# A change to a kernel

A Trainium2 kernel in raw Bass. Each change is traced through the code before it is run; then its result is given, and at the end why.

## The inputs

From the reference program:

~~~python
D_MODEL = 1024
BATCH = 1
SEQ = 128
DEPTH = 1
DEC_BATCH = 1
DEC_SEQ = 512
PAST_LEN = 256
GRID_W = 64
N_HEADS = 8
HEAD_DIM = 64
V_HEAD_DIM = 2 * HEAD_DIM
Q_WIDTH = N_HEADS * 2 * HEAD_DIM
ATTN_WIDTH = N_HEADS * V_HEAD_DIM
ROPE_AXIS_DIM = HEAD_DIM // 2
ROPE_BASE = 10000.0
Q_BLOCK = 128
CHUNK = 128
GMLP_WIDTH = D_MODEL
N_GMLP_GROUPS = 8
GMLP_GROUP_DIM = GMLP_WIDTH // N_GMLP_GROUPS
N_EXPERTS = 16
EC_CAPACITY_FACTOR = 2
D_EXPERT = 2048
IN_WIDTH = 2 * Q_WIDTH + ATTN_WIDTH + 2 * GMLP_WIDTH + 2 * D_MODEL
EPS = 1e-6
kernel_name = "hybrid_diffattn_gmlp_ecmoe_prefix_step"
_drawn_inputs = setup_inputs
def setup_inputs(seed: int = 0) -> dict:
    key = jax.random.key(seed)
    ks = jax.random.split(key, 32)
    f32 = jnp.float32
    nrm = lambda k, shape, s: jax.random.normal(k, shape, f32) * s
    D = D_MODEL
    return {
        'x_prompt': nrm(ks[0], (BATCH, SEQ, D), 1.0),
        'x_sample': nrm(ks[1], (DEC_BATCH, DEC_SEQ, D), 1.0),
        'cache_k': nrm(ks[2], (DEC_BATCH, DEPTH, PAST_LEN, N_HEADS, 2, HEAD_DIM), 1.0),
        'cache_v': nrm(ks[3], (DEC_BATCH, DEPTH, PAST_LEN, N_HEADS, V_HEAD_DIM), 1.0),
        'c': nrm(ks[4], (DEC_BATCH, D), 1.0),
        'c_ctx': nrm(ks[5], (D,), 1.0),
        'w_ada': nrm(ks[6], (DEPTH, D, 6 * D), D ** -0.5),
        'b_ada': nrm(ks[7], (DEPTH, 6 * D), 0.02),
        'norm1_g': 1.0 + nrm(ks[8], (DEPTH, D), 0.02),
        'norm2_g': 1.0 + nrm(ks[9], (DEPTH, D), 0.02),
        'w_in': nrm(ks[10], (DEPTH, D, IN_WIDTH), D ** -0.5),
        'q_norm_g': 1.0 + nrm(ks[11], (DEPTH, HEAD_DIM), 0.02),
        'k_norm_g': 1.0 + nrm(ks[12], (DEPTH, HEAD_DIM), 0.02),
        'lambda_q1': nrm(ks[13], (DEPTH, HEAD_DIM), 0.1),
        'lambda_k1': nrm(ks[14], (DEPTH, HEAD_DIM), 0.1),
        'lambda_q2': nrm(ks[15], (DEPTH, HEAD_DIM), 0.1),
        'lambda_k2': nrm(ks[16], (DEPTH, HEAD_DIM), 0.1),
        'subln_g': 1.0 + nrm(ks[17], (DEPTH, V_HEAD_DIM), 0.02),
        'gmlp_ln_g': 1.0 + nrm(ks[18], (DEPTH, GMLP_WIDTH), 0.02),
        'gmlp_ln_b': nrm(ks[19], (DEPTH, GMLP_WIDTH), 0.02),
        'w_spatial': nrm(ks[20], (DEPTH, N_GMLP_GROUPS, CHUNK, CHUNK), CHUNK ** -0.5),
        'b_spatial': 1.0 + nrm(ks[21], (DEPTH, N_GMLP_GROUPS, CHUNK), 0.02),
        'w_out': nrm(ks[22], (DEPTH, D, D), D ** -0.5),
        'w_router': nrm(ks[23], (DEPTH, D, N_EXPERTS), D ** -0.5),
        'w_gate_e': nrm(ks[24], (DEPTH, N_EXPERTS, D, D_EXPERT), D ** -0.5),
        'w_up_e': nrm(ks[25], (DEPTH, N_EXPERTS, D, D_EXPERT), D ** -0.5),
        'w_down_e': nrm(ks[26], (DEPTH, N_EXPERTS, D_EXPERT, D), D_EXPERT ** -0.5),
    }
def setup_inputs(seed=0):
    import zlib
    import numpy as np
    out = dict(_drawn_inputs(seed))
    spreads = {}
    factors = {'norm1_g': 3.367,
     'norm2_g': 2.952,
     'q_norm_g': 8.0,
     'k_norm_g': 3.112,
     'lambda_q1': 4.781,
     'lambda_k1': 5.044,
     'lambda_q2': 4.768,
     'lambda_k2': 4.994,
     'subln_g': 3.882,
     'gmlp_ln_g': 5.567,
     'gmlp_ln_b': 5.296,
     'b_spatial': 4.607}
    for name, (base, spread) in spreads.items():
        noise = np.random.default_rng([zlib.crc32(name.encode()), seed]).standard_normal(out[name].shape)
        drawn = base * np.exp(spread * noise) if base else spread * noise
        out[name] = __import__('jax').numpy.asarray(drawn.astype(out[name].dtype))
    for name, factor in factors.items():
        out[name] = (out[name] * factor).astype(out[name].dtype)
    return out
~~~

## The kernel

This version passes the check below. Parts that the changes do not touch are left out, as marked.

~~~python
from contextlib import ExitStack
import numpy as np
import concourse.bass as bass
from concourse import mybir
F32 = mybir.dt.float32
F32R = mybir.dt.float32r
U32 = mybir.dt.uint32
ALU = mybir.AluOpType
ACT = mybir.ActivationFunctionType
AX = mybir.AxisListType
P = 128
D = 1024
KT = D // P
LAT = 512
CTX = 128
NL = LAT // P
NT = NL + CTX // P
TOK = LAT + CTX
# ... lines 19 to 21 left out
HD = 64
VD = 128
G = 8
E = 16
FE = 2048
CAP_L = 2 * LAT // E
CAP_C = 2 * CTX // E
CAP = CAP_L + CAP_C
# ... lines 30 to 32 left out
CW = 512
CK = 4
# ... lines 35 to 37 left out
NR = 6
NP = 3
# ... lines 40 to 49 left out
EC = 24
# ... lines 51 to 60 left out
    before = [m for m in range(n) if RAW_SLOT[m] == RAW_SLOT[n]]
# ... lines 62 to 74 left out
    before = [m for m in SPLIT[:SPLIT_AT[n]] if split_slot(m) == split_slot(n)]
# ... lines 76 to 98 left out
NSTAGE = 3
# ... lines 100 to 140 left out
        return 6
    return 4 if TRANSPOSED[n][0] == "a" else 6 + (gates_of(QK_UNIT[of_kind(n, "qk")]) + 1) % 2
# ... lines 143 to 148 stand in the diff
NEX = len(EXPERT_SLOT)
ORDER = [NL] + list(range(NL))
PLACE = {t: p for p, t in enumerate(ORDER)}
def second_halves():
    first = ORDER[0]
    steps = [("C", 0), ("N", first, 0), ("W", first, 1), ("X", first, 0), ("X", ORDER[1], 0), ("N", first, 1), ("R", first)]
    for p in range(1, NT):
        t, before = ORDER[p], ORDER[p - 1]
        steps += [("X", before, 1)]
        steps += {2: [("A", 1)], 3: [("F", 0)]}.get(p, [])
        steps += [("S", before), ("N", t, 0)]
        steps += [("W", t, 1), ("L", before), ("N", t, 1)]
        if p < NT - 1:
            steps += [("P", before), ("R", t), ("X", ORDER[p + 1], 0)]
# ... lines 163 to 169 stand in the diff
BEFORE.update({("X", ORDER[p - 1], 1): ("W", ORDER[p], 1) for p in range(1, NT)})
SQUARES = [step[1:] for step in STEPS if step[0] == "N"]
# ... lines 172 to 174 left out
LG_PLACE = [0, 2, 1, 3, 4]
GROUP = [range(NL), range(NL, NT)]
# ... lines 177 to 183 stand in the diff
    return "act" if act else "dve", sum(1 for p in P2[:n + 1] if (p[0] == "X") == act)
def constants():
    half = HD // 4
    inv = np.float32(10000.0) ** (-np.arange(half, dtype=np.float32) / np.float32(half))
    row = np.repeat(np.arange(LAT // GRID_W, dtype=np.float32), GRID_W)[:, None] * inv
    col = np.tile(np.arange(GRID_W, dtype=np.float32), LAT // GRID_W)[:, None] * inv
# ... lines 190 to 194 left out
    sin[:LAT] = np.sin(ang) * sign
    rope = np.stack([a.reshape(NT, P, HD).transpose(1, 0, 2) for a in (cos, sin)], axis=1)
    ident = np.eye(P, dtype=np.float32)
    hilo = np.zeros((P, 2), np.float32)
    for strip in range(4):
        hilo[32 * strip:32 * strip + 2] = np.eye(2, dtype=np.float32)
# ... lines 201 to 207 stand in the diff
    q_d, k_d, v_d = (scratch(n, [TOK, D]) for n in ("q_scr", "k_scr", "v_scr"))
    xn_d = scratch("xn_scr", [TOK, D])
    gate_d = scratch("gate_scr", [2, 2, D])
    w_ada = A["w_ada"].rearrange("z k n -> (z k) n")
    w_in = A["w_in"].rearrange("z k n -> (z k) n")
    w_out = A["w_out"].rearrange("z k n -> (z k) n")
# ... lines 214 to 217 left out
    x_c = A["x_prompt"].rearrange("b p d -> p b d")
    ck = A["cache_k"].rearrange("b z (t p) h s d -> p (b z t) h (s d)", p=P)
    cv = A["cache_v"].rearrange("b z (t p) h d -> p (b z t) h d", p=P)
    out_k = O_k.rearrange("b z p h s d -> p (b z h s d)")
    out_v = O_v.rearrange("b z p h d -> p (b z h d)")
    y_l = O_ys.rearrange("b (t p) d -> p (b t) d", p=P)
# ... lines 224 to 229 stand in the diff
        kind, j = BLOCKS[n // 2]
        w = {"ada": w_ada, "wo": w_out}.get(kind, w_in)
        c = (COLUMN.get(kind, 0) + j) * CW
# ... lines 233 to 240 left out
    end = nc.sbuf_usable_end // 32 * 32
    at = [base]
    def place(name, shape, dt=F32, offset=None):
        size = 4 * int(np.prod(shape[1:]))
        o = at[0] if offset is None else offset
        assert o + size <= end, (name, o + size - end)
        if offset is None:
            at[0] += (size + 31) // 32 * 32
        return nc.alloc_sbuf_tensor_at(name, list(shape), dt, offset=o)
# ... lines 250 to 257 left out
    ident = place("ident_sb", [P, P])
# ... lines 259 to 264 left out
    rstd = place("rstd", [P, 40])
    newton = place("newton", [P, 40])
# ... lines 267 to 272 stand in the diff
    wspT = place("wspT", [P, G, P])
    bstat = place("bstat", [P, NT, 2, 6])
    mv = place("mv", [P, NT, 2])
    hilo = place("hilo_sb", [P, 2])
    pick = place("pick_sb", [P, 12, 2])
# ... lines 278 to 282 left out
    WORK = at[0]
# ... lines 284 to 333 left out
    x2 = place("x2", [P, NT, D], offset=WORK)
    xw = place("xw", [P, 2 * CW], offset=WORK + 4 * NT * D)
    p_sq = place("p_sq", [P, D], offset=WORK + 4 * NT * D + 4 * D)
    xn = [place(f"xn{i}", [P, D], offset=WORK + 8 * NT * D + 4 * D * i) for i in range(2)]
# ... lines 338 to 344 left out
    others = place("others", [P, E])
    older = place("older", [P, E])
    chosen = place("chosen", [P, E])
    assert at[0] <= KEEP + 4 * (5 * NT + 2 * NPAST) * P
    at[0] = KEEP + 4 * (5 * NT + 2 * NPAST) * P + 8 * D
    gate_l = place("gate_l", [2 * E, 2 * CAP_L])
    idx_ul = place("idx_ul", [2 * E, CAP_L], U32)
    idx_fl = place("idx_fl", [2 * E, 2 * CAP_L])
    gate_r = place("gate_r", [2 * E, 2 * CAP_L])
    idx_rl = place("idx_rl", [2 * E, 2 * CAP_L])
# ... lines 355 to 384 stand in the diff
    bank_all = nc.alloc_psum_tensor("banks", [P, 8, CW], F32)
    def bank(i):
        return bank_all[:, i, :]
    with ctx:
        def sem(name):
            return ctx.enter_context(nc.semaphore(name))
        def sems(names):
            return [sem(n) for n in names.split()]
        raw_in = [sem(f"raw_in{i}") for i in range(NRAWE + NOWN)]
        hi_done, lo_done, chunk_read = sems("hi_done lo_done chunk_read")
        dve_self, pool_self = sems("dve_self pool_self")
        rows_in, const_in, lam_in, wsp_in, ln_in, wr_in = sems("rows_in const_in lam_in wsp_in ln_in wr_in")
        x_load = [sem(f"x_load{t}") for t in range(NT)]
        rowsT_done, cols_ready, cond_ready, lam_sums, lam_exps = sems("rowsT_done cols_ready cond_ready lam_sums lam_exps")
        var_ready, log_ready, root_done = sems("var_ready log_ready root_done")
        ssum_ready, xn_ready, amp_ready, h_hi_ready, h_ready, k_hi, k_lo = sems("ssum_ready xn_ready amp_ready h_hi_ready h_ready k_hi k_lo")
        ada_done, m4_ready, conv_done, conv_ready = sems("ada_done m4_ready conv_done conv_ready")
        grow_out = [sem(f"grow_out{i}") for i in range(2)]
        piece_done, piece_out_act, piece_out_dve = sems("piece_done piece_out_act piece_out_dve")
        tab_ready, wspT_done, wspT_ready = sems("tab_ready wspT_done wspT_ready")
        sq_free, rstd_ready, swp_ready, qk_ready = sems("sq_free rstd_ready swp_ready qk_ready")
        qk_out = [sem(f"qk_out{i}") for i in range(2)]
        stage_out = [sem(f"stage_out{i}") for i in range(NSTAGE)]
        stage_mul, zn_pre, zn_ready = sems("stage_mul zn_pre zn_ready")
        qk_in, v_in = sem("qk_in"), [sem(f"v_in{i}") for i in range(2)]
        half_done, gate_out, gate_mul = sems("half_done gate_out gate_mul")
        tr_done, qk_hi = sems("tr_done qk_hi")
        tr_emptied = {"qk": sem("qk_lo"), "a": sem("aT_ready")}
        sc_done, max_done, exp_done = ([sem(f"{n}{i}") for i in range(2)] for n in ("sc_done", "max_done", "exp_done"))
        a_done, pv_done, o_ready, osq_ready, og_ready = sems("a_done pv_done o_ready osq_ready og_ready")
        merged, mhi_ready, gate1_in, x2_first, x2_ready, x2_sq, xn2_ready, x2_out = sems("merged mhi_ready gate1_in x2_first x2_ready x2_sq xn2_ready x2_out")
        xn_out = [sem(f"xn_out{i}") for i in range(2)]
        x2_in = [sem(f"x2_in{t}") for t in range(NT)]
        p2_done, p2_emptied, p2_out_act, rstd2_ready, wrs_ready, ones_ready = sems("p2_done p2_emptied p2_out_act rstd2_ready wrs_ready ones_ready")
# ... lines 419 to 424 stand in the diff
        block = ctx.enter_context(nc.Block(no_gpsimd_drain=True))
        def qk_parts(h, first, ps):
# ... lines 427 to 435 left out
        def wait_read(eng, n):
            b = n // 2
            kind, j = BLOCKS[b]
            if kind == "wo":
                eng.wait_ge(p2_done, P2.index(("W", ORDER[-1] if j else NT - 1, j)) + 1)
            elif b >= FIRST_B:
# ... lines 442 to 449 stand in the diff
        def wait_emptied(eng, step):
            who, count = emptied_piece2(P2.index(step))
            eng.wait_ge(p2_out[who], count)
        @block.sync
        def _(sp):
# ... lines 455 to 469 left out
            for i, name in enumerate(["lambda_q1", "lambda_k1", "lambda_q2", "lambda_k2"]):
                sp.dma_start(lamv[:, i, :], A[name].broadcast_to([P, HD])).then_inc(lam_in, 16)
            sp.dma_start(g_sub[:, :], A["subln_g"].broadcast_to([P, VD])).then_inc(lam_in, 16)
            for i, name in enumerate(["q_norm_g", "k_norm_g"]):
                sp.dma_start(tab[:, i, :, :, :].rearrange("p a t d -> p (a t d)"), A["rope"]).then_inc(lam_in, 16)
                sp.dma_start(gain[:, i, :], A[name].broadcast_to([P, HD])).then_inc(lam_in, 16)
            sp.dma_start(w_sp[:, :, :], A["w_spatial"].rearrange("z g p q -> p (z g) q")).then_inc(wsp_in, 16)
            sp.dma_start(w_r[:, :, :], A["w_router"].rearrange("z (k p) e -> p (z k) e", p=P)).then_inc(wr_in, 16)
# ... lines 478 to 511 left out
            for i in range(2):
                sp.dma_start(gate1[:, i, :], gate_d[i, 0:1, :].broadcast_to([P, D])).then_inc(gate1_in, 16)
            for t in range(NT):
                sp.wait_ge(merged, t + 1)
                sp.dma_start(x2[:, t, :], x_l[:, t, :] if t < NL else x_c[:, 0, :]).then_inc(x2_in[t], 16)
# ... lines 517 to 523 left out
            sp.wait_ge(p2_done, P2.index(("W", NT - 1, 0)) + 1)
            for i in range(3, 7):
                load_expert(i)
            for p, t in enumerate(ORDER):
                sp.wait_ge(x2_ready, p + 1)
                sp.dma_start(y_l[:, t, :] if t < NL else y_c[:, 0, :], x2[:, t, :]).then_inc(x2_out, 16)
                sp.wait_ge(xn2_ready, p + 1)
# ... lines 531 to 537 stand in the diff
                sp.dma_start(gate2_l[CAP_L * i:CAP_L * i + CAP_L, :], gate_d[0, 1:2, CW * i:CW * i + CW].broadcast_to([CAP_L, CW])).then_inc(gate2_in, 16)
            for i in range(4):
                c = slice(CW // 2 * i, CW // 2 * i + CW // 2)
                sp.dma_start(gate2_c[STRIP * i:STRIP * i + STRIP, :], gate_d[1, 1:2, c].broadcast_to([STRIP, CW // 2])).then_inc(gate2_in, 16)
            def expert_loads(e, last):
                for i in range(EC):
# ... lines 544 to 546 left out
                    src = expert_source(e, j) if j < EC else expert_source(e + 1, j - EC)
# ... lines 548 to 550 left out
                    sp.dma_start(expert_buffer(j % EC), src).then_inc(raw_in[EXPERT_SLOT[j % NEX]], 16)
# ... lines 552 to 556 left out
        def _(act):
            def hi(n):
# ... lines 559 to 562 left out
                nc.scalar.activation(w_hi[:, split_slot(n)], raw_slot(RAW_SLOT[n]), ACT.Copy).then_inc(hi_done, 1)
# ... lines 564 to 573 left out
            act.dma_start(rows[32:40, :], A["b_spatial"].rearrange("z g p -> (z g) p")).then_inc(rows_in, 16)
            act.dma_start(rows[40:NROWS, :], A["b_ada"].rearrange("z (k p) -> (z k) p", p=P)).then_inc(rows_in, 16)
            act.dma_start(ident[:, :], A["ident"]).then_inc(rows_in, 16)
            def take_ada(a):
# ... lines 578 to 581 left out
                nc.scalar.activation(m4[:, i % 2, :], bank(ada_bank(a)), ACT.Copy).then_inc(m4_ready, 1)
# ... lines 583 to 587 left out
            def hidden_hi(p):
                act.wait_ge(piece_out_dve, p + 1)
                src = stage[:, p % NSTAGE, :]
                if p < KT:
                    out = h_hi[:, p, 0:LAT]
                else:
                    k0 = 4 * (p - KT)
                    out = h_hi[:, k0:k0 + 4, LAT:TOK]
                    src = src.rearrange("p (k t) -> p k t", k=4)
                nc.scalar.activation(out, src, ACT.Copy).then_inc(h_hi_ready, 1)
            def first_hi(k):
                n = 2 * FIRST_K
                act.wait_ge(raw_in[RAW_SLOT[n]], raw_count(n))
                nc.scalar.activation(w_hi[:, split_slot(n), k], raw_slot(RAW_SLOT[n])[:, k], ACT.Copy).then_inc(*((k_hi, 1) if k < CK - 1 else (hi_done, 1)))
            square(0)
            square(1)
            act.wait_ge(cols_ready, 1)
            nc.scalar.activation(cond[:, :, 0:2], cols[:, 0:16].rearrange("p (a k) -> p k a", k=KT), ACT.Silu).then_inc(cond_ready, 1)
# ... lines 606 to 611 stand in the diff
            take_ada(0)
            take_ada(2)
            for k in range(3):
# ... lines 615 to 629 left out
            def copy_out(want):
                while seen[0] < want:
# ... lines 632 to 635 left out
                    if what == "a":
# ... lines 637 to 639 left out
                        nc.scalar.activation(out, ps[:, 0:k * P], ACT.Copy).then_inc(tr_emptied["a"], 1)
# ... lines 641 to 703 left out
            def output(u):
# ... lines 705 to 708 left out
                ps, scale = bank(weigh_bank(u))[:, 0:P], rinv[:, u % NR, 0:1]
# ... lines 710 to 754 left out
            for what, t, *half in STEPS:
                if what == "T":
                    for half in range(2):
                        n = P2.index(("T", t, half))
                        act.wait_ge(p2_done, n + 1)
                        nc.scalar.activation(m_hi[:, t, 4 * half:4 * half + 4, :], bank(n % RING).rearrange("p (k t) -> p k t", k=4),
                                             ACT.Copy).then_inc(mhi_ready, 1)
# ... lines 762 to 769 left out
                elif what == "N":
# ... lines 771 to 777 left out
                    nc.scalar.activation(p_sq[:, c], x2[:, t, c], ACT.Square, accum_out=newton[:, a:a + 1]).then_inc(x2_sq, 1)
                elif what == "R":
                    take_rsqrt(1, t)
                elif what == "S":
                    p = PLACE[t]
# ... lines 783 to 794 stand in the diff
                    act.wait_ge(p2_done, n + 1)
                    if PLACE[t] >= 2 and half == 0:
                        act.wait_ge(p2_done, P2.index(("L", ORDER[PLACE[t] - 2], 0)) + 1)
                    nc.scalar.activation(h2T[PLACE[t] % 2][:, 4 * half:4 * half + 4, :], bank(n % RING).rearrange("p (k t) -> p k t", k=4),
                                         ACT.Copy).then_inc(p2_out_act, 1)
                elif what == "P":
# ... lines 801 to 804 left out
            wait_emptied(act, P2[-1])
            def expert(e):
                act.wait_ge(chunk_read, e * EC + KT)
                for part in PARTS:
                    nc.scalar.activation(sg[:, part, :], bank(part), ACT.Silu).then_inc(sg_ready, 1)
# ... lines 810 to 813 left out
        def _(dve):
            chain = [0]
            def link(ins):
                chain[0] += 1
                ins.then_inc(dve_self, 1)
                dve.wait_ge(dve_self, chain[0])
# ... lines 820 to 1057 left out
            def heads_ask(first, last):
                c = slice(first * H, last * H)
                dve.wait_ge(osq_ready, NU - NT + last)
                nc.vector.tensor_scalar(var[:, c], var[:, c], 1.0 / VD, EPS, ALU.mult, ALU.add).then_inc(var_ready, 1)
# ... lines 1062 to 1065 left out
            for u in range(NU):
# ... lines 1067 to 1070 left out
                for s in range(2):
                    dve.wait_ge(sc_done[s], u + 1)
                    nb = nbias[:, u % 2, s:s + 1]
                    src = bank_all[:, 2 * s:2 * s + 2, :].rearrange("p a n -> p (a n)")[:, 0:nk]
# ... lines 1075 to 1092 left out
            def again(a):
                return a.unsqueeze(1).broadcast_to([2 * E, 2, CAP_L])
            def piece2(step):
                n = P2.index(step)
                dve.wait_ge(p2_done, n + 1)
                return bank(n % RING)
# ... lines 1099 to 1105 stand in the diff
                    dve.wait_ge(gate_out, 3 * NT + t + 1)
                    dve.wait_ge(og_ready, NU - NT + t + 1)
                    w = o_t[:, t, CW:]
                    link(nc.vector.scalar_tensor_tensor(out=w, in0=gate_s[:, t, :], scalar=1.0, in1=w, op0=ALU.add, op1=ALU.mult))
# ... lines 1110 to 1113 left out
                    last.then_inc(merged, 1)
# ... lines 1115 to 1118 left out
                elif what == "T":
                    for half in range(2):
# ... lines 1121 to 1123 left out
                        nc.vector.tensor_tensor(m_lo[:, t, c, :], ps.rearrange("p (k t) -> p k t", k=4), m_hi[:, t, c, :],
                                                ALU.subtract).then_inc(p2_emptied, 1)
                elif what == "W":
                    step = (what, t, *half)
# ... lines 1128 to 1135 left out
                    nc.vector.tensor_tensor(own, ps, gate1[:, int(t == NL), c], ALU.mult).then_inc(p2_emptied, 1)
                    wait_emptied(dve, step)
                    last = nc.vector.tensor_tensor(x2[:, t, c], x2[:, t, c], own, ALU.add).then_inc((x2_first, x2_ready)[half], 1)
                elif what == "N":
# ... lines 1140 to 1143 left out
                    else:
                        nc.vector.tensor_scalar(var[:, t:t + 1], newton[:, 16 + t:17 + t], 1.0 / D, part, ALU.mult, ALU.add).then_inc(var_ready, 1)
                elif what == "R":
                    finish_rsqrt(1, t, (rstd2_ready, PLACE[t] + 1))
                elif what == "L":
                    g = LG_PLACE[t]
                    nc.vector.scalar_tensor_tensor(out=lg[:, g, :], in0=piece2((what, t, 0))[:, 0:E], scalar=rstd[:, t:t + 1], in1=cst[:, int(t == NL), :],
                                                   op0=ALU.mult, op1=ALU.add).then_inc(p2_emptied, 1)
# ... lines 1152 to 1154 left out
                elif what == "U":
# ... lines 1156 to 1159 left out
                    nc.vector.tensor_tensor(lg[:, g, :], lg[:, g, :], rst[:, g, 3:4].broadcast_to([P, n, E]), ALU.mult).then_inc(aff_ready, 1)
                elif what == "A":
                    ps = piece2((what, t, 0))
                    if t == 0:
                        nc.vector.tensor_copy(affL[0][:, :], ps[0:2 * E, 0:LAT // 2]).then_inc(p2_emptied, 1)
                    else:
                        nc.vector.tensor_copy(affC[0][:, :], ps[0:E, 0:CTX]).then_inc(p2_emptied, 1)
                    wait_emptied(dve, (what, t, 0))
                elif what == "K":
# ... lines 1169 to 1177 left out
                    elif latent:
                        nc.vector.tensor_copy(gate_l[:, CAP_L:], gate_l[:, 0:CAP_L])
                        nc.vector.tensor_copy(twice(gate_r), again(gate_l[:, 0:CAP_L][:, ::-1])).then_inc(top_ready, 1)
                        link(found)
                        nc.vector.tensor_copy(twice(idx_fl), again(idx_ul[:, :]))
# ... lines 1183 to 1192 stand in the diff
                    link(nc.vector.tensor_copy(older[:, :], gate_b))
                    link(nc.vector.tensor_tensor(chosen[:, :], gate_a, older[:, :], ALU.is_ge))
                    nc.vector.tensor_scalar(others[:, :], chosen[:, :], -1.0, 1.0, ALU.mult, ALU.add)
                    nc.vector.tensor_tensor(gate_l2[:, :], gate_a, older[:, :], ALU.max).then_inc(p2_emptied, 1)
                    wait_emptied(dve, (what, t, 0))
                elif what == "J":
                    ps = piece2((what, t, 0))
# ... lines 1200 to 1228 stand in the diff
                else:
                    dve.wait_ge(chunk_read, e * EC + EC)
# ... lines 1231 to 1241 left out
            dve.wait_ge(ampx_ready, 4)
            for half in range(2):
                tokens_modulated(0, half)
            def expert(e, first, last):
                for n, part in enumerate(PARTS):
# ... lines 1247 to 1250 left out
                    dve.wait_ge(sg_ready, e * 3 + (n + 1))
# ... lines 1252 to 1254 left out
                    if n != 1:
                        dve.wait_ge(hid_ready, e * 3 + (n + 1))
                        parts = slice(2, 3) if part == 2 else slice(0, 2)
                        nc.vector.transpose(hT[:, parts, :, :].rearrange("p a f t -> p (a f t)"),
                                            hid[:, parts, :].rearrange("p a n -> p (a n)")).then_inc(ht_ready, 1)
# ... lines 1260 to 1268 left out
        def _(pool):
            for p in range(2 * NT):
                pool.wait_ge(h_hi_ready, p + 1)
                src = stage[:, p % NSTAGE, :]
                if p < KT:
                    h, l = h_hi[:, p, 0:LAT], h_lo[:, p, 0:LAT]
                else:
                    k0 = 4 * (p - KT)
                    h, l = h_hi[:, k0:k0 + 4, LAT:TOK], h_lo[:, k0:k0 + 4, LAT:TOK]
                    src = src.rearrange("p (k t) -> p k t", k=4)
# ... lines 1279 to 1296 left out
            def qk_store(which):
# ... lines 1298 to 1301 left out
                src = qk_raw[i % 2]
                pool.dma_start(tiles(k_d if kind == "k" else q_d)[:, :, c:c + CW], src[:, :, :]).then_inc(qk_out[i % 2], 16)
                if kind == "k":
                    pool.dma_start(out_k[:, c:c + CW], src[:, NL, :]).then_inc(qk_out[i % 2], 16)
            of_before = None
            for b in range(4, FIRST_B):
# ... lines 1308 to 1317 left out
                if (kind, j) == ("zv", 0):
# ... lines 1319 to 1321 left out
                    pool.dma_start(ln_g[:, :], A["gmlp_ln_g"].broadcast_to([P, D])).then_inc(ln_in, 16)
                    pool.dma_start(ln_b[:, :], A["gmlp_ln_b"].broadcast_to([P, D])).then_inc(ln_in, 16)
                if kind == "v":
                    for t in range(NT):
                        if j == 1:
                            pool.wait_ge(zn_pre, t + 1)
                            nc.gpsimd.tensor_tensor(ob[:, t, :], ob[:, t, :], ln_b[:, :], ALU.add).then_inc(zn_ready, 1)
# ... lines 1329 to 1338 left out
                w = o_t[:, t, h * P:(h + 1) * P]
                nc.gpsimd.tensor_tensor(w, w, g_sub[:, :], ALU.mult).then_inc(og_ready, 1)
# ... lines 1341 to 1347 stand in the diff
                    pool.wait_ge(yc_added, 64 * e)
                for i in range(4):
                    pool.indirect_dma_start(y_quarter, bass.IndirectOffsetOnAxis(ap=idx_c[i][:, e:e + 1], axis=0),
                                            yeg_c[STRIP * i:STRIP * i + CAP_C, :], None, compute_op=ALU.add).then_inc(yc_added, 16)
                pool.wait_ge(yeg_ready, 2 * e + 2)
                if e >= 1:
# ... lines 1354 to 1365 stand in the diff
                scatter(e)
            pool.wait_ge(yl_added, 16 * E)
            pool.wait_ge(yc_added, 64 * E)
        @block.tensor
        def _(pe):
# ... lines 1371 to 1476 left out
            def transposes(want):
                while done[0] < want:
# ... lines 1479 to 1488 left out
                    for i in range(k):
                        m = first + i
                        if what == "a":
                            src = p_0[:, which % NP, m * P:(m + 1) * P]
                        else:
                            src = q_h[:, m, :] if m < NT else k_h[:, m - NT, :]
# ... lines 1495 to 1499 left out
            for b in range(4, FIRST_B):
                kind, j = BLOCKS[b]
                if not amid(b):
                    for t in range(NL if b == FIRST_K else 0, NT):
                        ps = piece(PIECE_AT[b, t])
                        for n in (2 * b, 2 * b + 1):
                            if t == 0:
                                pe.wait_ge(lo_done, SPLIT_AT[n] + 1)
                            for k in range(CK):
                                kk = (n % 2) * CK + k
# ... lines 1510 to 1533 left out
            def half_piece(i):
# ... lines 1535 to 1544 left out
                for k in range(CK):
                    kk = half * CK + k
# ... lines 1547 to 1603 left out
            def piece2(step):
                n = P2.index(step)
                if n >= RING:
                    wait_emptied(pe, P2[n - RING])
                return bank(n % RING)
            def finished(step, last):
                assert P2[made[0]] == step, (made[0], step)
                made[0] += 1
                last.then_inc(p2_done, 1)
# ... lines 1613 to 1630 left out
            for what, t, *half in STEPS:
                step = (what, t, *half)
# ... lines 1633 to 1679 left out
                elif what == "J":
                    pe.wait_ge(top_ready, t + 1)
                    ps = piece2((what, t, 0))
                    a, b = ((gate_l, gate_r), (idx_fl, idx_rl))[t]
                    nc.tensor.transpose(ps[:, 0:2 * E], a[:, :], ident[0:2 * E, 0:2 * E])
                    last = nc.tensor.transpose(ps[:, 2 * E:4 * E], b[:, :], ident[0:2 * E, 0:2 * E])
                    finished((what, t, 0), last)
# ... lines 1687 to 1705 stand in the diff
                for i in range(4):
                    done = nc.tensor.matmul(out(i), left(i), right(i), start=first, stop=last)
                return done
            def strip(b, i, width):
                return bank(b)[STRIP * i:STRIP * i + STRIP, 0:width]
# ... lines 1711 to 1722 left out
            def expert(e, first, last_e):
                for i in range(ES):
                    if first and i in (0, 4):
                        pe.wait_ge(xe_ready, i // 4 + 1)
                    if not first and i == 0:
                        pe.wait_ge(xe_ready, e * 2 + 2)
                    pe.wait_ge(*expert_loaded(e, i))
                    w = expert_buffer(i)
                    for n, part in enumerate(PARTS):
                        last = hidden_part(3 * (i // KT), part, i % KT, w)
# ... lines 1733 to 1742 stand in the diff
                for f in range(FE // P if last_e else AHEAD):
                    if f % 2 == 0:
                        pe.wait_ge(*expert_loaded(e, ES + f // 2))
                    last = down_context(f, down_rows(f))
                if last_e:
# ... lines 1748 to 1782 left out
~~~

## The check

Each version is built for the chip and then run in the instruction-level simulator with its race detector on. The run must end, and the outputs must be finite and agree with the reference within bounds. A version can fail by a data race, a semaphore race, a deadlock, NaN or inf, wrong values, a read of memory that it has not written, or a refusal by the build. The simulator fills memory that was never written with NaN and refuses most reads of bytes that still belong to an earlier tile.

## Change 1, to the kernel above

~~~diff
--- before.py
+++ after.py
@@ -143,6 +143,8 @@
 ES = 16
 STRIP = 32
 COLS_X = CAP_L + STRIP
+PARTS_X = COLS_X // STRIP
+QUARTER = D // 4
 PARTS = (2, 0, 1)
 AHEAD = 6
 EXPERT_SLOT = [2, 0, 1] + [NRAWE + i for i in range(4, 8)] + list(range(NRAW, NRAWE)) + [NRAWE + 2, NRAWE + 3]
@@ -163,7 +165,7 @@
         steps += {1: [("U", 1)], 2: [("K", CAP_L // 8), ("K", CAP_L // 8 + 1)]}.get(p, [])
     last = ORDER[-1]
     return steps + [("X", last, 1), ("R", last), ("P", before), ("L", last), ("P", last), ("U", 0), ("A", 0), ("S", last), ("D", 0)] \
-        + [("K", i) for i in range(CAP_L // 8)] + [("J", 0), ("J", 1)]
+        + [("K", i) for i in range(CAP_L // 8)] + [("J", 0), ("J", 1), ("G", 0)]
 STEPS = [("M", 0), ("T", 0), ("O", 0), ("Q", 0), ("B", 0), ("Q", 1), ("M", 1), ("W", 0, 0), ("T", 1), ("H", 0), ("M", 2), ("T", 2), ("M", 3), ("W", 1, 0), ("T", 3), ("M", 4),
          ("W", 2, 0), ("T", 4), ("B", 1), ("W", 3, 0), ("B", 2), ("W", 4, 0)] + second_halves()
 BEFORE = {("T", 2): ("W", 1, 0), ("T", 3): ("W", 2, 0), ("T", 4): ("W", 3, 0)}
@@ -177,7 +179,7 @@
 def pieces_of(step):
     if step[0] in "WX":
         return [step]
-    return [(step[0], step[1], i) for i in range({"C": 1, "T": 2, "L": 1, "A": 1, "J": 1, "F": 1}.get(step[0], 0))]
+    return [(step[0], step[1], i) for i in range({"C": 1, "T": 2, "L": 1, "A": 1, "J": 1, "F": 1, "G": 1}.get(step[0], 0))]
 P2 = [p for step in STEPS for p in pieces_of(step)]
 def emptied_piece2(n):
     act = P2[n][0] == "X"
@@ -201,7 +203,8 @@
     pick = np.zeros((P, 12, 2), np.float32)
     for a in range(12):
         pick[a, a] = 1.0
-    return {"rope": rope.reshape(P, -1), "ident": ident, "hilo": hilo, "pick": pick.reshape(P, -1)}
+    quarter = np.repeat(np.arange(4, dtype=np.float32), P // 4)[:, None]
+    return {"rope": rope.reshape(P, -1), "ident": ident, "hilo": hilo, "pick": pick.reshape(P, -1), "quarter": quarter}
 def trunk_program(nc, A, O_y, O_ys, O_k, O_v):
     def scratch(name, shape):
         return nc.dram_tensor(name, shape, F32, kind="Internal").ap()
@@ -224,6 +227,7 @@
     y_c = O_y.rearrange("b p d -> p b d")
     y_half = O_ys.rearrange("b t (s c) -> (b t s) c", c=CW)
     y_quarter = O_y.rearrange("b t (s c) -> (b t s) c", c=CW // 2)
+    xn_quarter = xn_d.rearrange("t (s c) -> (t s) c", c=QUARTER)
     def tiles(d):
         return d.rearrange("(t p) n -> p t n", p=P)
     def chunk_source(n):
@@ -267,6 +271,7 @@
     lam = place("lam", [P, 8])
     w_r = place("w_r", [P, KT, E])
     g_sub = place("g_sub", [P, VD])
+    quarter = place("quarter_sb", [P, 1])
     KEEP = at[0]
     tab = place("tab", [P, 2, 2, NT, HD])
     gain = place("gain", [P, 2, HD])
@@ -355,30 +360,33 @@
     gate_x = place("gate_x", [E, CAP_C])
     gate_sx = place("gate_sx", [E, 4, STRIP])
     idx_ux = place("idx_ux", [E, CAP_C], U32)
-    idx_fx = place("idx_fx", [E, CAP])
+    idx_fx = place("idx_fx", [E, CAP_C])
+    idx_sx = place("idx_sx", [E, 4, STRIP])
     assert at[0] <= WORK - 512
+    spread = place("spread", [P, 2, P], offset=WORK - 4 * NT * CW + 1024)
     at[0] = MID
     raw_x = place("raw_x", [P, NRAWX, CK, CW])
-    amp_x = place("amp_x", [P, KT, CAP])
-    shift_x = place("shift_x", [P, KT, CAP])
+    amp_x = place("amp_x", [P, KT, COLS_X])
+    shift_x = place("shift_x", [P, KT, COLS_X])
     gate2_l = place("gate2_l", [P, CW])
     gate2_c = place("gate2_c", [P, CW // 2])
     yeg_l = place("yeg_l", [P, CW])
     yeg_c = place("yeg_c", [P, CW // 2])
-    xm = place("xm", [P, KT * CAP])
+    xm = place("xm", [P, KT, COLS_X])
     assert at[0] <= LOW
     at[0] = KEEP
     xe = place("xe", [P, KT, COLS_X])
     hT = place("hT", [P, 3, FE // P, STRIP])
     sg = place("sg", [P, 3, CW])
     hid = place("hid", [P, 3, CW])
-    idx_g = place("idx_g", [CAP, E], U32)
+    idx_g = [place(f"idx_g{g}", [P, E], U32) for g in range(PARTS_X)]
     idx_l = place("idx_l", [P, E], U32)
     idx_c = [place(f"idx_c{i}", [CAP_C, E], U32) for i in range(4)]
     gate_l2 = place("gate_l2", [P, E])
     gate_c4 = place("gate_c4", [P, E])
     assert at[0] <= WORK - 512
-    xg = place("xg", [CAP, D], offset=WORK)
+    xg = place("xg", [P, PARTS_X, QUARTER], offset=WORK)
+    xt = place("xt", [P, PARTS_X, KT, STRIP], offset=WORK + 4 * COLS_X * KT)
     def raw_slot(i):
         return raw[:, i] if i < NRAW else raw_x[:, i - NRAW] if i < NRAWE else raw_k[(i - NRAWE) // 2][:, i % 2]
     ctx = ExitStack()
@@ -419,6 +427,7 @@
         p2_out = {"dve": p2_emptied, "act": p2_out_act}
         lgb_ready, lge_ready, aff_ready, top_ready, idx_ready, idxg_ready = sems("lgb_ready lge_ready aff_ready top_ready idx_ready idxg_ready")
         ampx_ready, xg_in, xt_done, xm_done = sems("ampx_ready xg_in xt_done xm_done")
+        quarter_in, older_ready, spread_ready = sems("quarter_in older_ready spread_ready")
         xe_ready, sg_ready, up_done, hid_ready, ht_ready = sems("xe_ready sg_ready up_done hid_ready ht_ready")
         yeg_ready, gate2_in = sems("yeg_ready gate2_in")
         context_done, latent_done, yl_added, yc_added = sems("context_done latent_done yl_added yc_added")
@@ -442,8 +451,6 @@
                 eng.wait_ge(half_done, HALVES * (b - FIRST_B) + HALVES - 1 + n % 2)
             else:
                 eng.wait_ge(piece_done, PIECE_AT[b, NT - 1] + 1)
-        def token_bank(e, half):
-            return (7, 6)[half] if isinstance(e, int) and e == 0 else (2, 0)[half]
         def expert_loaded(e, i):
             slot = EXPERT_SLOT[i % NEX]
             return raw_in[slot], e * (16 * EC // NEX) + 16 * (RAW_BEFORE[slot] + i // NEX + 1)
@@ -531,7 +538,7 @@
                 sp.dma_start(xn_d[t * P:(t + 1) * P, :], xn[p % 2][:, :]).then_inc(xn_out[p % 2], 16)
             for i in range(7, 10):
                 load_expert(i)
-            sp.wait_ge(xg_in, 16)
+            sp.wait_ge(xg_in, 16 * PARTS_X)
             for i in range(10, NEX):
                 load_expert(i)
             for i in range(2):
@@ -606,6 +613,7 @@
             act.dma_start(hilo[:, :], A["hilo"]).then_inc(const_in, 16)
             act.dma_start(pick[:, :, :].rearrange("p a b -> p (a b)"), A["pick"]).then_inc(const_in, 16)
             act.dma_start(b12[:, :], A["b_ada"].rearrange("z (a n) -> (z a) n", n=CW)).then_inc(const_in, 16)
+            act.dma_start(quarter[:, :], A["quarter"]).then_inc(quarter_in, 16)
             square(2)
             square(3)
             take_root(0, NL)
@@ -783,12 +791,13 @@
                     act.wait_ge(rstd2_ready, p + 1)
                     if p >= 2:
                         act.wait_ge(xn_out[p % 2], 16 * (p // 2))
-                    nc.scalar.activation(xn[p % 2][:, :], x2[:, t, :], ACT.Copy, scale=rstd[:, t:t + 1]).then_inc(xn2_ready, 1)
+                    nc.scalar.activation(xn[p % 2][:, :].rearrange("p (q k i) -> p k q i", q=4, k=KT), x2[:, t, :].rearrange("p (k q i) -> p k q i", q=4, k=KT),
+                                         ACT.Copy, scale=rstd[:, t:t + 1]).then_inc(xn2_ready, 1)
                 elif what == "D":
                     act.wait_ge(p2_done, P2.index(("W", ORDER[-1], 1)) + 1)
                     for out, src in ((amp_x, amp2[:, :, :]), (shift_x, mcol[:, 2, :, :])):
                         nc.scalar.activation(out[:, :, 0:CAP_L], src[:, :, 0:1].broadcast_to([P, KT, CAP_L]), ACT.Copy).then_inc(ampx_ready, 1)
-                        nc.scalar.activation(out[:, :, CAP_L:CAP], src[:, :, 1:2].broadcast_to([P, KT, CAP_C]), ACT.Copy).then_inc(ampx_ready, 1)
+                        nc.scalar.activation(out[:, :, CAP_L:COLS_X], src[:, :, 1:2].broadcast_to([P, KT, STRIP]), ACT.Copy).then_inc(ampx_ready, 1)
                 elif what == "X":
                     half = half[0]
                     n = P2.index((what, t, half))
@@ -1099,7 +1108,7 @@
             for what, t, *half in STEPS:
                 if what == "C":
                     nc.vector.memset(gate_sx[:, :, :], 0.0)
-                    link(nc.vector.memset(idx_fx[:, :], 0.0))
+                    link(nc.vector.memset(idx_sx[:, :, :], 0.0))
                     nc.vector.tensor_copy(cst[:, :, :].rearrange("p c e -> p (c e)"), piece2(("C", t, 0))[:, 0:2 * E]).then_inc(p2_emptied, 1)
                     wait_emptied(dve, ("C", t, 0))
                 elif what == "M":
@@ -1183,10 +1192,11 @@
                         nc.vector.tensor_copy(twice(idx_rl), again(idx_ul[:, ::-1])).then_inc(top_ready, 1)
                     else:
                         link(found)
-                        link(nc.vector.tensor_copy(idx_fx[:, CAP_L:CAP], idx_ux[:, :]))
+                        link(nc.vector.tensor_copy(idx_fx[:, :], idx_ux[:, :]))
                         for i in range(4):
                             nc.vector.tensor_copy(gate_sx[:, i, 0:CAP_C], gate_x[:, :])
-                        nc.vector.tensor_scalar(idx_fx[:, CAP_L:CAP], idx_fx[:, CAP_L:CAP], float(LAT), None, ALU.add).then_inc(idx_ready, 1)
+                            last = nc.vector.tensor_scalar(idx_sx[:, i, 0:CAP_C], idx_fx[:, :], float(LAT), None, ALU.add)
+                        last.then_inc(idx_ready, 1)
                 elif what == "J" and t == 0:
                     ps = piece2((what, t, 0))
                     gate_a, gate_b = ps[:, 0:E], ps[:, 3 * E:4 * E]
@@ -1200,29 +1210,37 @@
                     idx_a, idx_b = ps[:, 0:E], ps[:, 3 * E:4 * E]
                     nc.vector.tensor_tensor(chosen[:, :], idx_a, chosen[:, :], ALU.mult)
                     link(nc.vector.scalar_tensor_tensor(out=others[:, :], in0=idx_b, scalar=float(LAT // 2), in1=others[:, :], op0=ALU.add, op1=ALU.mult))
-                    link(nc.vector.tensor_tensor(older[:, :], chosen[:, :], others[:, :], ALU.add))
-                    nc.vector.tensor_copy(idx_g[0:CAP_L, :], older[0:CAP_L, :]).then_inc(idxg_ready, 1)
+                    nc.vector.tensor_tensor(older[:, :], chosen[:, :], others[:, :], ALU.add).then_inc(older_ready, 1)
+                    dve.wait_ge(older_ready, 1)
                     for i in range(2):
                         rows = slice(CAP_L * i, CAP_L * i + CAP_L)
                         last = nc.vector.tensor_scalar(idx_l[rows, :], older[rows, :], 2.0, float(i), ALU.mult, ALU.add)
                     last.then_inc(p2_emptied, 1)
                 elif what == "F":
                     ps = piece2(("F", 0, 0))
-                    nc.vector.tensor_copy(idx_g[CAP_L:CAP, :], ps[CAP_L:CAP, 0:E]).then_inc(idxg_ready, 1)
+                    dve.wait_ge(quarter_in, 16)
+                    nc.vector.tensor_scalar(idx_g[2][:, :], ps[:, 0:E], 4.0, quarter[:, 0:1], ALU.mult, ALU.add).then_inc(idxg_ready, 1)
                     for i in range(4):
-                        nc.vector.tensor_scalar(idx_c[i][:, :], ps[0:CAP_C, E:2 * E], 4.0, float(i - 4 * LAT), ALU.mult, ALU.add)
-                    nc.vector.tensor_copy(gate_c4[:, :], ps[:, 2 * E:3 * E]).then_inc(p2_emptied, 1)
+                        nc.vector.tensor_scalar(idx_c[i][:, :], ps[0:CAP_C, 0:E], 4.0, float(i - 4 * LAT), ALU.mult, ALU.add)
+                    nc.vector.tensor_copy(gate_c4[:, :], ps[:, E:2 * E]).then_inc(p2_emptied, 1)
+                elif what == "G":
+                    ps = piece2(("G", 0, 0))
+                    nc.vector.tensor_scalar(idx_g[0][:, :], ps[:, 0:E], 4.0, quarter[:, 0:1], ALU.mult, ALU.add).then_inc(idxg_ready, 1)
+                    nc.vector.tensor_scalar(idx_g[1][:, :], ps[:, E:2 * E], 4.0, quarter[:, 0:1], ALU.mult, ALU.add).then_inc(p2_emptied, 1)
             wait_emptied(dve, P2[-1])
-            nc.vector.memset(xe[:, :, CAP:COLS_X], 0.0)
             def col(a, x):
                 return a[:, x:x + 1] if isinstance(x, int) else a[:, bass.ds(x, 1)]
             def tokens_modulated(e, half):
+                if half == 0:
+                    dve.wait_ge(xg_in, e * (16 * PARTS_X) + 16 * PARTS_X)
+                c = slice(half * 4 * STRIP, (half + 1) * 4 * STRIP)
+                k = slice(4 * half, 4 * half + 4)
+                nc.vector.transpose(xt[:, :, k, :].rearrange("p g k t -> p g (k t)"), xg[:, :, c]).then_inc(xt_done, 1)
                 dve.wait_ge(xt_done, e * 2 + (half + 1))
-                c = slice(half * 4 * CAP, (half + 1) * 4 * CAP)
-                k = slice(4 * half, 4 * half + 4)
-                nc.vector.tensor_tensor(xm[:, c], bank(token_bank(e, half))[:, 0:4 * CAP], amp_x[:, k, :].rearrange("p k c -> p (k c)"), ALU.mult).then_inc(xm_done, 1)
+                parts = lambda a: a[:, k, :].rearrange("p k (g t) -> p k g t", t=STRIP)
+                nc.vector.tensor_tensor(parts(xm), xt[:, :, k, :].rearrange("p g k t -> p k g t"), parts(amp_x), ALU.mult).then_inc(xm_done, 1)
                 dve.wait_ge(xm_done, e * 2 + (half + 1))
-                nc.vector.tensor_tensor(xe[:, k, 0:CAP], xm[:, c].rearrange("p (k c) -> p k c", k=4), shift_x[:, k, :], ALU.add).then_inc(xe_ready, 1)
+                nc.vector.tensor_tensor(xe[:, k, :], xm[:, k, :], shift_x[:, k, :], ALU.add).then_inc(xe_ready, 1)
             def gated_output(e, first, last):
                 if last:
                     dve.wait_ge(context_done, 1)
@@ -1341,7 +1359,8 @@
             def gather(e):
                 if e >= 1:
                     pool.wait_ge(xt_done, 2 * e)
-                pool.indirect_dma_start(xg[:, :], None, xn_d, bass.IndirectOffsetOnAxis(ap=idx_g[:, e:e + 1], axis=0)).then_inc(xg_in, 16)
+                for g in range(PARTS_X):
+                    pool.indirect_dma_start(xg[:, g, :], None, xn_quarter, bass.IndirectOffsetOnAxis(ap=idx_g[g][:, e:e + 1], axis=0)).then_inc(xg_in, 16)
             def scatter(e):
                 pool.wait_ge(yeg_ready, 2 * e + 1)
                 if e >= 1:
@@ -1354,12 +1373,16 @@
                     pool.wait_ge(yl_added, 16 * e)
                 pool.indirect_dma_start(y_half, bass.IndirectOffsetOnAxis(ap=idx_l[:, e:e + 1], axis=0), yeg_l[:, :], None,
                                         compute_op=ALU.add).then_inc(yl_added, 16)
+            pool.wait_ge(merged, NT)
+            for g in range(2):
+                nc.gpsimd.tensor_copy(spread[:, g, :].rearrange("p (q t) -> p q t", q=4),
+                                      ident[:, STRIP * g:STRIP * g + STRIP].unsqueeze(1).broadcast_to([P, 4, STRIP])).then_inc(spread_ready, 1)
             pool.wait_ge(xn_out[0], 16 * 3)
             pool.wait_ge(xn_out[1], 16 * 2)
+            pool.wait_ge(x2_out, 16 * NT)
             pool.wait_ge(idxg_ready, 2)
+            wait_emptied(pool, P2[-1])
             gather(0)
-            pool.wait_ge(x2_out, 16 * NT)
-            wait_emptied(pool, P2[-1])
             for e in range(E):
                 if e + 1 < E:
                     gather(e + 1)
@@ -1687,19 +1710,17 @@
                 elif what == "F":
                     pe.wait_ge(idx_ready, 1)
                     ps = piece2((what, t, 0))
-                    nc.tensor.transpose(ps[0:CAP, 0:E], idx_fx[:, :], ident[0:E, 0:E])
-                    nc.tensor.transpose(ps[0:CAP_C, E:2 * E], idx_fx[:, CAP_L:CAP], ident[0:E, 0:E])
-                    last = nc.tensor.transpose(ps[:, 2 * E:3 * E], gate_sx[:, :, :].rearrange("e a t -> e (a t)"), ident[0:E, 0:E])
+                    nc.tensor.transpose(ps[:, 0:E], idx_sx[:, :, :].rearrange("e a t -> e (a t)"), ident[0:E, 0:E])
+                    last = nc.tensor.transpose(ps[:, E:2 * E], gate_sx[:, :, :].rearrange("e a t -> e (a t)"), ident[0:E, 0:E])
                     finished((what, t, 0), last)
-            def token_transposes(e, half):
-                pe.wait_ge(xg_in, e * 16 + 16)
-                for k in range(4):
-                    kk = 4 * half + k
-                    last = nc.tensor.transpose(bank(token_bank(e, half))[:, k * CAP:(k + 1) * CAP], xg[:, kk * P:(kk + 1) * P], ident[0:CAP, 0:CAP])
-                last.then_inc(xt_done, 1)
+                elif what == "G":
+                    pe.wait_ge(spread_ready, 2)
+                    pe.wait_ge(older_ready, 1)
+                    ps = piece2((what, t, 0))
+                    for g in range(2):
+                        last = nc.tensor.matmul(ps[:, g * E:(g + 1) * E], spread[:, g, :], older[:, :], start=True, stop=True)
+                    finished((what, t, 0), last)
             meanwhile(MEANWHILE[0], 7)
-            for half in range(2):
-                token_transposes(0, half)
             wait_emptied(pe, P2[-1])
             meanwhile(MEANWHILE[1], 5)
             def in_strips(out, left, right, first, last):
@@ -1733,10 +1754,6 @@
                         if i == ES - 1 and n < 2:
                             last.then_inc(up_done, 1)
                     last.then_inc(chunk_read, 1)
-                if not last_e:
-                    for half in range(2):
-                        pe.wait_ge(sg_ready, e * 3 + (half + 1))
-                        token_transposes(e + 1, half)
                 if not first:
                     pe.wait_ge(yeg_ready, e * 2)
                 pe.wait_ge(ht_ready, e * 2 + 1)
~~~

### Trace

**1. The diff in order.**
- Constants: PARTS_X = (64+32)/32 = 3, QUARTER = 256. A "G" piece is appended to STEPS and P2.
- Constants and views: `quarter` (p//32) as a new input; `xn_quarter`, 4 rows of 256 per token.
- SBUF: `quarter_sb` before KEEP; `idx_fx` shrinks, `idx_sx` is new; `spread` at WORK-9216; amp_x, shift_x, xm widen to 96 columns; idx_g becomes three tiles; xg is reshaped; xt is new.
- Semaphores: quarter_in, older_ready, spread_ready. token_bank goes.
- SP: the xg_in wait becomes 48. ACT: quarter load, permuted xn, wider amp and shift.
- DVE: idx_sx, J, F, G, tokens_modulated; the xe memset goes. Pool: three gathers, spread, reordered waits. PE: F, G; token_transposes goes.

**2. Does the piece bookkeeping still agree?** P2 gains ("G",0,0) at its end, so earlier indices and ring banks stay. PE reaches "G" last, and `finished` asserts the same order. DVE increments p2_emptied once in G, on the idx_g[1] write. `emptied_piece2` counts G under "dve". PE's `piece2` waits on the bank's previous user. The count is consistent.

**3. Is the new gather layout right?** ACT views xn as `p (q k i) -> p k q i` and x2 as `p (k q i) -> p k q i`, both [128,8,4,32]. Row 4·token+q of xn_quarter then holds features k·128+q·32+i at column k·32+i. Partition q·32+t of gather g must fetch row 4·idx(32g+t)+q.

The 32×32 block transpose sends (q·32+t, k·32+i) to (q·32+i, k·32+t). So xt[q·32+i, g, k, t] is feature k·128+(q·32+i), which is the layout xe had. The views agree.

**4. Do the indices come out so?** spread[p,g,q,t] = ident[p,32g+t], so `matmul(spread[:,g,:], older)` gives older[32g+t] on partition q·32+t. K is 128, and `older` is written over all partitions, since ps[:,0:4E] comes from transposes of [32,128]. There is no NaN in the contraction. The values are integers below 512 against a one-hot fp32 operand.

The second `start=True` clears bits, not data, and nothing accumulates afterwards, so the first 16 columns survive. For F, the transpose of idx_sx [16,128] gives partition i·32+t; pads are 0, so they fetch rows 0 to 3, which are valid. idx_c is 4(idx+512)+i-2048, as before. This closes.

**5. Are pad columns harmful?** xe columns 80 to 95 were zeros and now hold token 0, modulated by context values, finite. gate_sx is zeroed on those rows and the scatter reads `yeg_c[STRIP * i:STRIP * i + CAP_C, :]` only. amp_x and shift_x now cover 64:96, so the removed memset leaves nothing unwritten.

**6. xg and xt over x2.** xg takes 3·256·4 = 3072 bytes at WORK and xt the next 3072, both over x2 tiles 0 and 1. Could the output DMA still be reading x2? Pool now waits `x2_out, 16 * NT` and `wait_emptied(pool, P2[-1])` before gather(0). ACT's xn reads precede xn_out. xt is written by DVE after xg_in reaches 48, which inherits those waits.

**7. Counts on xg_in and xt_done.** Expert 0 waits for 48, expert 1 for 96, expert 15 for 768. gather(e) first waits `xt_done, 2 * e`: for e=1 that is both transposes of expert 0, which follow the wait for 48. So increments from two experts are never in flight together, and within one expert only the full count is awaited. SP's wait for 48 is met by gather(0) alone. The counts hold.

**8. idx_g before gather.** idxg_ready reaches 2 through F and G's first write; idx_g[1] is covered by P2[-1]. quarter is awaited by DVE in F before its first read. idx_g grows 128 bytes: KEEP+21504 plus 192, 64, 256, 64, 64 ends at 22144, below the gate_l start at KEEP+23040.

**9. Removed PE work: which waits went with it?** token_transposes(e+1) waited sg_ready e·3+1 and e·3+2, and through xt_done ordered DVE's overwrite of xe after PE's hidden matmuls of e. Is that write-after-read now open? Hidden chunk 15 reads k=7.

DVE still produces hid for all three parts of expert e. hid needs the finished up products, whose last matmuls carry up_done and chunk_read; TensorE matmuls complete in order, as the Trainium skill's TensorE page states. The exact DVE waits and the place of the later tokens_modulated call are left out. If the call follows the hid loop, the order stands. Even after the first part only, half 0 touches k 0 to 3, long since read.

On PE, the following down matmul still waits ht_ready, and the next expert waits xe_ready. No printed line loses its order.

**10. Could a circular wait appear?** tokens(e+1) needs gather(e+1), issued after scatter(e-1), which needs yeg_ready of e-1. The old chain had the same dependency through PE. G needs spread, which needs merged=5, and M 4 is early in STEPS. Pool's wait for x2_out is fed by SP before SP's own xg_in wait. No cycle shows.

**11. spread's bytes.** It covers WORK-9216 to WORK-8192; 4·NT·CW suggests the gate_s region, dead once merged reaches NT, which Pool awaits. The ident read is ordered through PE work feeding merged. Whether gate_r, idx_rl or affL reach those bytes depends on omitted placements. If they did, K would overwrite spread before G. This stays unresolved, as do the assertions on LOW (1536 bytes more) and on WORK-512 (256 more before 32-byte rounding).

**12. Operand legality.** The Pool copy is SBUF to SBUF. `tensor_scalar` takes one PSUM input and a [P,1] SBUF scalar. Permuted patterns have three free dimensions. The DVE transpose takes [128,3,128] with runs of 128, so each 32-column block lies within one run. The Trainium skill allows 32×32 blocks; for this three-dimensional pattern it does not say.

**13. Weighing.** The printed lines show no certain fault. The riskiest new access is the gather into xg over x2, closed by `pool.wait_ge(x2_out, 16 * NT)`. Residual doubt lies in spread's placement, the space assertions and xe's reuse order. The forecast is a pass.

Verdict before the run: it passes the check (chance of passing: 68 in 100).

### Result

The version passed the check. It also gave the right result on a Trainium2 chip.

## Why change 1 passed

A near version was refused by the build:

~~~text
AssertionError: matmul: the stationary operand (lhsT) lowers to [[128, 128], [0, 4], [1, 32]], which must be a [K, M] pattern with exactly one free dimension (got 3 dims including the partition dim); slice or rearrange lhsT so its free dims merge (the compiler back end: "RHS AP can only have one free dimension")
  line 1792, in kernel: trunk_program(nc, aps, *outs)
  line 1387, in trunk_program: @block.tensor
  line 1716, in _: last = nc.tensor.matmul(ps[:, g * E:(g + 1) * E], spread, older[:, :], start=True, stop=True)
~~~

From that version to this one:

~~~diff
--- before.py
+++ after.py
@@ -364,4 +364,5 @@
     idx_sx = place("idx_sx", [E, 4, STRIP])
     assert at[0] <= WORK - 512
+    spread = place("spread", [P, 2, P], offset=WORK - 4 * NT * CW + 1024)
     at[0] = MID
     raw_x = place("raw_x", [P, NRAWX, CK, CW])
@@ -427,5 +428,5 @@
         lgb_ready, lge_ready, aff_ready, top_ready, idx_ready, idxg_ready = sems("lgb_ready lge_ready aff_ready top_ready idx_ready idxg_ready")
         ampx_ready, xg_in, xt_done, xm_done = sems("ampx_ready xg_in xt_done xm_done")
-        quarter_in, older_ready = sems("quarter_in older_ready")
+        quarter_in, older_ready, spread_ready = sems("quarter_in older_ready spread_ready")
         xe_ready, sg_ready, up_done, hid_ready, ht_ready = sems("xe_ready sg_ready up_done hid_ready ht_ready")
         yeg_ready, gate2_in = sems("yeg_ready gate2_in")
@@ -1373,4 +1374,8 @@
                 pool.indirect_dma_start(y_half, bass.IndirectOffsetOnAxis(ap=idx_l[:, e:e + 1], axis=0), yeg_l[:, :], None,
                                         compute_op=ALU.add).then_inc(yl_added, 16)
+            pool.wait_ge(merged, NT)
+            for g in range(2):
+                nc.gpsimd.tensor_copy(spread[:, g, :].rearrange("p (q t) -> p q t", q=4),
+                                      ident[:, STRIP * g:STRIP * g + STRIP].unsqueeze(1).broadcast_to([P, 4, STRIP])).then_inc(spread_ready, 1)
             pool.wait_ge(xn_out[0], 16 * 3)
             pool.wait_ge(xn_out[1], 16 * 2)
@@ -1710,9 +1715,9 @@
                     finished((what, t, 0), last)
                 elif what == "G":
+                    pe.wait_ge(spread_ready, 2)
                     pe.wait_ge(older_ready, 1)
                     ps = piece2((what, t, 0))
                     for g in range(2):
-                        spread = ident[:, STRIP * g:STRIP * g + STRIP].unsqueeze(1).broadcast_to([P, 4, STRIP])
-                        last = nc.tensor.matmul(ps[:, g * E:(g + 1) * E], spread, older[:, :], start=True, stop=True)
+                        last = nc.tensor.matmul(ps[:, g * E:(g + 1) * E], spread[:, g, :], older[:, :], start=True, stop=True)
                     finished((what, t, 0), last)
             meanwhile(MEANWHILE[0], 7)
~~~

The change could most easily have broken at the new "G" matmul, which must repeat each of 32 index rows on four partition groups.

The near version did the repeat inside the operand: `ident[:, STRIP * g:STRIP * g + STRIP].unsqueeze(1).broadcast_to([P, 4, STRIP])` went straight in as lhsT. It lowers to `[[128, 128], [0, 4], [1, 32]]`: a partition dimension and two free dimensions. A step of 0 over 4 cannot merge with a step of 1 over 32. The build's message states the deciding rule: lhsT must be "a [K, M] pattern with exactly one free dimension".

This version has Pool write the repeat out. `nc.gpsimd.tensor_copy(spread[:, g, :].rearrange("p (q t) -> p q t", q=4), ...)` takes the broadcast as a copy source, and the matmul takes `spread[:, g, :]`, 128 contiguous columns in one free dimension.

The new buffer then needs ordering, which the code gives. `pool.wait_ge(merged, NT)` precedes the writes, and `pe.wait_ge(spread_ready, 2)` holds the matmul until both copies are done. That the placement at `WORK - 4 * NT * CW + 1024` is otherwise free rests on lines left out; the passing race check supports it for the simulator, and the chip run gave the right result.

The trace in hindsight. The forecast was right.

Step 4 comes nearest to the deciding place: it takes `spread[:, g, :]` as a one-hot operand and checks its values, K and partitions. Step 12 checks the legality of the Pool copy, `tensor_scalar` and the DVE transpose, but not the free dimensions of lhsT, where the near version failed.

Recounted and confirmed: 3072 bytes each for xg and xt, 22144 against 23040, 1536 and 256 bytes of growth, and 48, 96 and 768 on xg_in.

Step 9 rested on omitted DVE lines and step 11 on omitted placements, with "suggests the gate_s region" a guess. The result settles the space assertions and the transpose pattern; for the overlap and xe reuse it shows no race in the simulator.

To carry over. When a change feeds a broadcast or rearranged view to a matmul as lhsT, count its free dimensions after merging: without a DoubleRow `perf_mode`, this builder accepts exactly one. If the view is copied out to satisfy that, check who writes the copy and which wait holds the matmul.
